# A change to a kernel

A Trainium2 kernel in raw Bass. Each change is traced through the code before it is run; then its result is given, and at the end why.

## The inputs

From the reference program:

~~~python
D_MODEL = 2048
BATCH = 1
SEQ = 256
DEPTH = 1
SSM_WIDTH = D_MODEL // 2
SSM_GROUP = 16
SSM_GROUPS = SSM_WIDTH // SSM_GROUP
SSM_STATE = 64
DT_MIN = 0.001
DT_MAX = 0.1
ATTN_HEADS = 8
HEAD_DIM = 128
ATTN_WIDTH = ATTN_HEADS * HEAD_DIM
MOBA_BLOCK = 256
MOBA_TOPK = 3
Q_BLOCK = 128
REL_BUCKETS = 32
REL_MAX_DIST = 128
D_FF = 4 * D_MODEL
N_MOD = 6
EPS = 1e-6
NEG_INF = -1e30
IN_WIDTH = SSM_WIDTH + 3 * ATTN_WIDTH + 2 * D_MODEL
D_RNN = 2048
N_RNN_BLOCKS = 8
RNN_BLOCK = D_RNN // N_RNN_BLOCKS
CONV_WIDTH = 4
LRU_C = 8.0
N_Q_HEADS = 32
N_KV_HEADS = 4
HEAD_DIM_2 = 64
Q_GROUP = N_Q_HEADS // N_KV_HEADS
WINDOW = 128
ATTN_BLOCK = 128
ROPE_THETA = 10000.0
D_FF_2 = 4 * D_MODEL
RMS_EPS = 1e-6
NEG_INF_2 = -1e30
IN_SPLITS = (D_RNN, D_RNN, N_Q_HEADS * HEAD_DIM_2, N_KV_HEADS * HEAD_DIM_2, N_KV_HEADS * HEAD_DIM_2, D_MODEL, D_MODEL)
IN_OFFSETS = tuple(int(o) for o in np.cumsum(IN_SPLITS)[:-1])
D_IN = int(sum(IN_SPLITS))
_drawn_inputs = setup_inputs
def setup_inputs(seed=0):
    out = dict(first_inputs(seed))
    for name, value in second_inputs(seed + 1).items():
        if name != "x":
            out[name + "_2"] = value
    return out
def setup_inputs(seed=0):
    import zlib
    import numpy as np
    out = dict(_drawn_inputs(seed))
    spreads = {}
    factors = {'rel_bias': 2.681,
     'norm_mix_g': 8.0,
     'ssm_a_re': 64.0,
     'ssm_a_im': 64.0,
     'ssm_log_dt': 64.0,
     'ssm_b_re': 64.0,
     'ssm_b_im': 64.0,
     'ssm_c_re': 64.0,
     'ssm_c_im': 64.0,
     'b_glu': 35.349,
     'norm_mlp_g': 5.078,
     'b_rg_a_2': 61.472,
     'b_rg_x_2': 8.0,
     'attn_sinks_2': 4.004,
     'conv_b_2': 3.519}
    for name, (base, spread) in spreads.items():
        noise = np.random.default_rng([zlib.crc32(name.encode()), seed]).standard_normal(out[name].shape)
        drawn = base * np.exp(spread * noise) if base else spread * noise
        out[name] = __import__('jax').numpy.asarray(drawn.astype(out[name].dtype))
    for name, factor in factors.items():
        out[name] = (out[name] * factor).astype(out[name].dtype)
    return out
~~~

## The kernel

This version passes the check below. Parts that the changes do not touch are left out, as marked.

~~~python
from contextlib import ExitStack
import math
import numpy as np
import concourse.bass as bass
from concourse import mybir
from concourse.alu_op_type import AluOpType as ALU
F32 = mybir.dt.float32
F32R = mybir.dt.float32r
I32 = mybir.dt.int32
ACT = mybir.ActivationFunctionType
AX = mybir.AxisListType.X
P = 128
T = 256
# ... lines 14 to 17 left out
LOOK = 3
# ... lines 19 to 22 left out
LAG = 2
HALF = 128
EARLY = {46: (0,), 49: (1,), 52: (2,), 55: (3,), 59: (4,), 63: (5, 6, 7)}
TAKEN = {49: 0, 52: 1, 55: 2, 58: 3, 61: 4}
NEARLY = 8
NWIDE = 56
SSM0 = 11
STRIDE = 7
ONE_SUM = (1, 3)
MAGIC = 12582912.0
TWO_PI = 2.0 * math.pi
GELU_C = 0.7978845608028654
GELU_A = 0.044715
# ... lines 36 to 41 left out
def bucket_of(n):
    if n < 16:
        return n
    v = np.log(np.float32(n) / np.float32(16)) / np.float32(math.log(128 / 16)) * np.float32(16)
# ... lines 46 to 76 left out
    def one(self):
        self.n += 1
        return self.n
# ... lines 80 to 85 left out
class Operand:
    def __init__(self, R, *blocks):
        self.R, self.blocks = R, blocks
    def hi(self, k, n=1):
        o = self.blocks[k // 8] * 4096 + (k % 8) * T
        return self.R[:, o:o + n * T]
    def lo(self, k, n=1):
        o = self.blocks[k // 8] * 4096 + 2048 + (k % 8) * T
        return self.R[:, o:o + n * T]
# ... lines 95 to 97 left out
class Panel:
    def __init__(self, name, i, first, units, nk, operand, ready, freed, by_token=False):
        self.name, self.i, self.first, self.units, self.nk = name, i, first, units, nk
# ... lines 101 to 104 left out
        self.ids = list(range(first, first + units))
    @property
    def last(self):
        return self.ids[-1]
def phase_tick(p):
    return SSM0 + p + p // STRIDE
# ... lines 111 to 125 left out
def program(nc, ctx, I, out, scr_x, scr_b):
# ... lines 127 to 134 left out
    R = sb("R", [P, 16384], F32R)
    F = sb("F", [P, 21504])
# ... lines 137 to 143 left out
    ss = sb("ss", [P, T])
    rstd = sb("rstd", [P, T])
    aacc = sb("aacc", [P, 1024])
    PS = ctx.enter_context(nc.psum_tensor("PS", [P, 8, 512], F32))
    def fv(off, n):
        return F[:, off:off + n]
    def f3(off, k, n=T):
        return F[:, off:off + k * n].rearrange("p (k n) -> p k n", k=k)
    w2 = lambda n: I[n].rearrange("o a b -> (o a) b")
    rows = lambda n: I[n].rearrange("o (k p) -> (o k) p", p=P)
    XT, GA, GB, U, E0, STG, BB, SW, XN, LB, CT = 0, 0, 4096, 8192, 10240, 12288, 14336, 14336, 17408, 17408, 19456
# ... lines 155 to 163 left out
    lb = F[:, LB:LB + 2048].rearrange("p (c f s) -> p c f s", c=2, f=8)
    ct = F[:, CT:CT + 2048].rearrange("p (c f s) -> p c f s", c=2, f=8)
    ffr = F[:, FFR:FFR + 2048].rearrange("p (r n) -> p r n", r=2)
# ... lines 167 to 171 left out
    col = lambda c, n=16: cols[:, c:c + n]
    dcol = lambda i, n=16: der[:, i, 0:n]
    cact, A1, A2, hbg, spc, hba, hbx, eps = (dcol(i) for i in range(8))
    th_c, lam9, lam10, lamz, lamz2, lamq, eps2, gfp = dcol(8), dcol(9), dcol(10), dcol(11), dcol(12), dcol(13), dcol(14, 1), dcol(15)
    gfc, gpo, gmp, gpl = col(C_GF), col(C_POST), col(C_MPRE), col(C_MPOST)
    pv = lambda i: pw[:, i, :]
    are, aim = col(C_AR, 32), col(C_AI, 32)
# ... lines 179 to 185 stand in the diff
    ptmp16 = fv(16384, 1024).rearrange("p (k n) -> p k n", k=16)
    halves = lambda a: a.rearrange("p c (h n) -> p (c h) n", h=2)
    ebase = (GB, E0)
    cos128, sin128, z_turn, z_first = dt_, th_, a_[:, 0:2], a_[:, 2:4]
    def etable(ft):
        o = ebase[ft // 4] + ft % 4 * 512
        return f3(o, 4, HALF), f3(o + 2048, 4, HALF)
    def e_at(ft):
        return e_done, ft // 4 + 1
# ... lines 195 to 197 left out
    awv = F[:, AW:AW + 3 * 772].rearrange("p (r n) -> p r n", r=3)
    SCALE1 = 128.0 ** -0.5
    aw2 = F[:, 17408:17408 + 2 * 1600].rearrange("p (r n) -> p r n", r=2)
    cosb, sinb, nz, zz = (fv(ROT + i * 256, 256) for i in range(4))
    invf = part[:, 0:1]
    Ot, Xt = (F[:, o:o + 4096].rearrange("p (i n) -> p i n", i=2) for o in (O, 14336))
# ... lines 204 to 207 left out
    nb = lambda v, k=4: v.unsqueeze(1).broadcast_to([P, k, T])
    h, yg, ys, ya, mg, h2, hid = (Operand(R, *b) for b in ((0, 1), (2,), (0,), (3,), (1, 2), (0, 3), (1, 2)))
# ... lines 210 to 216 left out
    v_own, a_own, g_own = sem("v_own"), sem("a_own"), sem("g_own")
    vt, at, gt_ = Tally(), Tally(), Tally()
# ... lines 219 to 230 left out
    evac_v = {n: sem("v_" + n) for n in ("ps", "pa", "res1", "res2", "hid", "conv", "rp", "ap", "o")}
    e_done = sem("e_done")
    bu_done, rot_done, scan_done, z_used, post_done, y_done = (sem(n) for n in (
        "bu_done", "rot_done", "scan_done", "z_used", "post_done", "y_done"))
    gelu_v, gelu_a, yg_ready = sem("gelu_v"), sem("gelu_a"), sem("yg_ready")
# ... lines 236 to 256 left out
    panels, unit_src, panel_of = [], [], []
    def panel(name, i, W, k0, nkt, c0, operand, ready, freed, by_token=False):
        v = W.rearrange("(k p) n -> p k n", p=P)
        x = Panel(name, i, len(unit_src), nkt // 2, 2, operand, ready, freed, by_token)
        for u in range(nkt // 2):
            unit_src.append(v[:, k0 + 2 * u:k0 + 2 * u + 2, c0:c0 + 512])
            panel_of.append(x)
        panels.append(x)
        return x
    def rg_panel(name, p, W, freed):
# ... lines 267 to 269 left out
        panel_of.append(x)
        panels.append(x)
# ... lines 272 to 276 left out
    unit_src, panel_of = [unit_src[n] for n in turns], [panel_of[n] for n in turns]
    for x in panels:
        x.ids = [n for n in range(16) if panel_of[n] is x]
# ... lines 280 to 285 left out
    for i in range(2):
        panel("glu", i, w2("w_glu"), 0, 8, i * 512, yg, lambda k: (yg_ready, k + 1), (ys_ready, i + 1))
    for i in range(4):
        panel("ps", i, w2("w_proj_ssm"), 0, 8, i * 512, ys, lambda k: (ys_ready, k // 4 + 1), (evac_v["ps"], i + 1))
    for i in range(4):
        panel("pa", i, w2("w_proj_attn"), 0, 8, i * 512, ya, lambda k: (ya_ready, k + 1), (evac_v["pa"], i + 1))
# ... lines 292 to 325 left out
    assert len(unit_src) == NW
    end_of = {(x.name, x.i): x.last for x in panels}
    ends = {x.last: x for x in panels}
    place = {id(x): n for n, x in enumerate(panels)}
    for x in panels:
# ... lines 331 to 334 left out
        else:
            x.bank = 2 * (place[id(x)] % 2)
# ... lines 337 to 339 left out
    units = []
    acc_groups = [(1, 0), (1, 1), (2, 0), (2, 1), (3, 0), (3, 1), (4, 0), (4, 1), (5, 0), (5, 1)]
    def ada_src(g, q, kt):
        return wada[kt * P:(kt + 1) * P, g * D + q * 1024:g * D + q * 1024 + 1024].rearrange("p (k n) -> p k n", k=1)
    def weight_unit(n):
        return "w", n, 4 if panel_of[n].nk == 4 else 2, unit_src[n]
    for a in range(NADA):
        kt, q = a % 32 // 2, a // 32
        units.append(("acc", 16 * q + kt, 1, ada_src(1, q, kt)) if a % 2 == 0 else ("row", 16 * q + kt, 1, ada_src(0, q, kt)))
        units += [weight_unit(n) for n in EARLY.get(a, ())]
    NSTART = len(units)
    extra = [("acc", 32 + 16 * n + kt, 1, ada_src(g, q, kt)) for n, (g, q) in enumerate(acc_groups[2:]) for kt in range(16)]
    xs_, ys_ = zip(*ADAP)
    resume = 0
    for n in range(NEARLY, NW):
        units.append(weight_unit(n))
        while extra and n >= resume and 128 - len(extra) < int(np.interp(n, xs_, ys_)):
            units.append(extra.pop(0))
            if len(extra) % 16 == 0:
                resume = n + 2 + LAG
    assert not extra
    at_unit = {u[1]: j for j, u in enumerate(units) if u[0] == "w"}
    at_ada = [j for j, u in enumerate(units[:NSTART]) if u[0] != "w"]
    TICKS = []
    for a in range(NADA):
        TICKS += [a - NADA] + ([TAKEN[a]] if a in TAKEN else [])
    TICKS += range(len(TAKEN), NW)
    def prepared(n):
        if n < 0:
            return [at_ada[n + NADA]] + [at_unit[i] for i in EARLY.get(n + NADA, ())[:2]]
        if n < len(TAKEN):
            return []
        if n == len(TAKEN):
            return range(at_unit[NEARLY - 2] + 1, at_unit[n + LOOK] + 1)
        first = at_unit[min(n - 1 + LOOK, NW - 1)] + 1
        return range(first, at_unit[min(n + LOOK, NW - 1)] + 1)
    acc_tick = {units[j][1]: n for n in TICKS for j in prepared(n) if units[j][0] == "acc"}
    close_tick = [-32, len(TAKEN)] + [acc_tick[16 * g + 15] + LAG for g in range(2, 10)]
    phase_of = [n - SSM0 - (n - SSM0) // (STRIDE + 1) for n in close_tick]
    close_bank = [6 if 7 <= p < 79 and (p - 7) % 16 >= 8 else 7 for p in phase_of]
    close_bank[:2] = [4, 4]
    row_bank, row_close_bank = (0, 7), (2, 5)
    norm_bank, rstd1 = (1, 5), PS[:, 4, T:2 * T]
    def slot(j):
        return j % STAGES if j < NWIDE else j % RAWN
    users = [[j for j in range(len(units)) if slot(j) == i] for i in range(STAGES)]
    nth = {j: n for u in users for n, j in enumerate(u)}
    def words(j):
        i = slot(j)
        return raw[:, i, :] if i < RAWN else fv(E0 + 1024 * (i - RAWN), 1024)
    def before(j):
        return users[slot(j)][nth[j] - 1] if nth[j] else None
    def consumed(j):
        kind, n = units[j][0], units[j][1]
# ... lines 394 to 396 left out
    def modacc_at(g, q):
        return modacc, acc_groups.index((g, q)) + 1
    def sync_program():
        for j, (kind, n, nk, src) in enumerate(units):
# ... lines 401 to 410 left out
    ROW_CLOSE, NORM1 = [-31, len(TAKEN)], [-27, len(TAKEN) + 1]
    def tensor_program():
        free = {b: (h_ready, 8) if b < 4 else None for b in range(8)}
        def wait_bank(b):
            if free[b] is not None:
                pe.wait_ge(*free[b])
# ... lines 417 to 428 left out
        def x_turn():
# ... lines 430 to 432 left out
            for f2 in range(8):
# ... lines 434 to 441 left out
                free[bank] = (x_copied, f2 + 1)
                if f2 % 2:
                    yield
        def stats(point, src, made, read, bank=4):
# ... lines 446 to 449 left out
            free[bank] = read
        def stats_by_tile(point, ahead, first, read):
# ... lines 452 to 454 left out
            pe.matmul(PS[:, 4, 0:T], ones[:, :], ss[:, :], start=True, stop=False)
# ... lines 456 to 459 left out
            free[4] = read
        def x_sums():
# ... lines 462 to 470 left out
            free[4] = a_once.at("std1")
# ... lines 472 to 483 left out
        def row_close(q):
# ... lines 485 to 494 left out
            if q:
                for bank in (4, 5, 6, 7):
                    free[bank] = (h_ready, 16)
            yield
        def acc_close(g, bank):
# ... lines 500 to 505 left out
            free[bank] = (modacc, g + 1)
            yield
        def matrices():
            xh2 = F[:, 15360:16384].rearrange("p (f s) -> p f s", f=8)
# ... lines 510 to 512 left out
            for ci in range(2):
# ... lines 514 to 516 left out
                for half in range(2):
# ... lines 518 to 522 left out
                    free[5 + half] = (m_copied, n)
                    yield
            pe.wait_ge(c_masked, 1)
            for ci in range(2):
                for half in range(2):
# ... lines 528 to 532 left out
                    free[5 + half] = (m_copied, n)
                    yield
        def ssm():
            pe.wait_ge(m_copied, 8)
            for i in range(36):
                if i < 32:
                    ft, j = i // 4, i % 4
                    if i % 16 == 0:
                        pe.wait_ge(evac_a["u"], i // 16 + 1)
                    wait_bank(4 + i % 2)
                    rs = slice(32 * j, 32 * j + 32)
# ... lines 544 to 550 stand in the diff
                    ft, j = r // 4, r % 4
                    yb = 6 + ft % 2
                    pe.wait_ge(post_done, r + 1)
                    if j == 0:
                        wait_bank(yb)
                    for ci in range(2):
                        t = pe.matmul(PS[32 * j:32 * j + 32, yb, 0:T], ct[:, ci, ft, 32 * j:32 * j + 32], sv_[r % 2][:, ci, :],
                                      start=(ci == 0), stop=(ci == 1))
                    t.then_inc(y_done, 1)
                    free[yb] = (gelu_v, 3 * ft + 1)
                yield from ssm_pause(2 * i + 1)
        def bias_tiles():
            pe.wait_ge(bias_in, 16 * 9)
            for i in range(4):
                wait_bank(4 + i % 2)
                pe.matmul(PS[:, 4 + i % 2, :], fv(AW + 2320, P), fv(AW + i * 512, 512), start=True, stop=True).then_inc(bh_done, 1)
                free[4 + i % 2] = (bh_copied, i + 1)
                yield
        def turn_v(g):
            pe.wait_ge(evac_a["v"], g + 1)
            for i in range(2):
# ... lines 572 to 575 left out
                free[7] = (v_copied, 2 * g + i + 1)
                yield
        def head(hd):
# ... lines 579 to 598 left out
            free[ba] = (ya_ready, hd + 1)
            yield
        def stats3():
# ... lines 602 to 604 left out
            stats("stat3b", ss[:, :], (n_sum, SQ_WO), a_once.at("std3b"), 5)
        def swap_halves(i, n, dst):
# ... lines 607 to 613 left out
            free[4] = free[5] = (q_v, 3 * i + 1)
            yield
        def turn_v2():
# ... lines 617 to 622 left out
            free[6] = (v_copied, 5)
            yield
        def pair(pr):
# ... lines 626 to 631 left out
            for x in range(2):
                hs = slice(64 * x, 64 * x + 64)
                wait_bank(ba[x])
                pe.matmul(PS[:, ba[x], 0:256], F[hs, qt + 128:qt + 256], F[hs, KK + kv * T:KK + kv * T + T], start=True, stop=True)
                t = pe.matmul(PS[:, ba[x], 256:384], F[hs, qt:qt + 128], F[hs, KK + kv * T:KK + kv * T + 128], start=True, stop=True)
# ... lines 637 to 656 left out
            free[ba[0]] = free[ba[1]] = (o2_copied, pr + 1)
            yield
        def stats4b():
            pe.wait_ge(n_sum, SQ_END)
            wait_bank(4)
            for i in range(2):
                t = pe.matmul(PS[:, 4, i:i + 1], ss[:, i * P:i * P + P], ones[:, 0:1], start=True, stop=True)
            t.then_inc(p_once.sem, 1)
            free[4] = v_once.at("rs4")
            yield
        def turn_x():
            pe.wait_ge(n_sum, SQ_END)
            for j in range(8):
# ... lines 670 to 675 left out
                free[bank] = (f_copied, j + 1)
                yield
        def main(n):
            if n < 0:
# ... lines 680 to 682 left out
                if units[j][0] == "row":
                    row_matmuls(units[j][1], j)
                return
            x = panel_of[n]
            u = x.ids.index(n)
            if u == 0:
                mine = range(x.bank, x.bank + x.banks)
                for b in mine:
                    if b == x.bank or free[b] != free[b - 1]:
                        wait_bank(b)
                for b in mine:
                    free[b] = x.freed
# ... lines 695 to 705 left out
            for c, k, m in todo:
# ... lines 707 to 710 left out
                end = u == x.units - 1 and (c, k, m) == [t for t in todo if t[2] == m][-1]
                first = u == 0 and bank not in begun
                begun.add(bank)
                if x.two_sums:
                    pe.matmul(PS[:, bank, :].rearrange("p (h n) -> p h n", h=2), whi[:, s, c:c + P], x.operand.both(k),
                              start=first, stop=end, skip_group_check=True)
                    t = pe.matmul(PS[:, bank, 0:T], wlo[:, s, c:c + P], x.operand.hi(k), start=False, stop=end, skip_group_check=True)
                    continue
                o = PS[:, bank, (m % 2) * T:(m % 2) * T + T]
                pe.matmul(o, whi[:, s, c:c + P], x.operand.hi(k), start=first, stop=False, skip_group_check=True)
                pe.matmul(o, whi[:, s, c:c + P], x.operand.lo(k), start=False, stop=False, skip_group_check=True)
                t = pe.matmul(o, wlo[:, s, c:c + P], x.operand.hi(k), start=False, stop=end, skip_group_check=True)
            t.then_inc(unit_done, 1)
        def unit_by_token(x, u, s):
            for kk in range(2):
# ... lines 726 to 728 left out
                for i in range(2):
                    o, first, end = PS[:, x.bank + i, :], k == 0, k == 2 * x.units - 1
                    hi, lo = (a[:, i * P:i * P + P] for a in (x.operand.hi(k), x.operand.lo(k)))
                    pe.matmul(o, hi, whi[:, s, w], start=first, stop=False)
                    pe.matmul(o, lo, whi[:, s, w], start=False, stop=False)
                    t = pe.matmul(o, hi, wlo[:, s, w], start=False, stop=end)
            t.then_inc(unit_done, 1)
        def side(n):
# ... lines 737 to 746 left out
            if n == SSM0:
                new.append(ssm())
            for g, t in enumerate(close_tick):
# ... lines 750 to 779 left out
    def vector_program():
# ... lines 781 to 789 left out
        def widened():
            v.wait_ge(small_in, 16 * 18)
            v.tensor_copy(S3[64:96, :].rearrange("p (s n) -> p s n", s=2),
                          ldt[64:96, :].unsqueeze(2).broadcast_to([32, 2, 64])).then_inc(v_once.sem, 1)
# ... lines 794 to 819 left out
        def inverse(std):
            v.wait_ge(*a_once.at(std))
            v.reciprocal(rstd[:, :], rstd[:, :]).then_inc(v_once.sem, 1)
        def parameters():
# ... lines 824 to 853 left out
            v.tensor_tensor(d_, d_, g_, ALU.subtract).then_inc(v_own, 1)
# ... lines 855 to 887 left out
        def matrices():
            xh = F[:, 15360:16384].rearrange("p (t s q) -> p t s q", t=32, s=2)
            m_ = fv(18432, 1024).rearrange("p (c t q) -> p c t q", c=2, t=32)
            bc = lambda x: x.unsqueeze(2).broadcast_to([P, 32, 16])
            bre, bim = (bsr[:, i, :].rearrange("p (t q) -> p t q", t=32) for i in range(2))
            spread = F[:, CT:CT + 2048].rearrange("p (c f s n) -> p c f s n", c=2, f=8, s=2)
# ... lines 894 to 904 left out
            for ci in range(2):
                a, b, op = ((bre, bim, ALU.subtract), (bim, bre, ALU.add))[ci]
# ... lines 907 to 923 left out
        def norm1(q):
# ... lines 925 to 928 left out
            if q == 0:
                v.wait_ge(*a_once.at("std1"))
                v.reciprocal(rstd1, rstd[:, :]).then_inc(v_once.sem, 1)
# ... lines 932 to 935 left out
            for n in range(10):
                if n > 1:
                    k = 8 * q + n - 2
                    v.wait_ge(n1_hi, k + 1)
                    v.scalar_tensor_tensor(h.lo(k), tile(k), mod[:, k:k + 1], h.hi(k).bitcast(F32),
                                           ALU.add, ALU.subtract).then_inc(h_ready, 1)
# ... lines 942 to 948 left out
        def modulation(kind, g):
            o = 8 * g if kind == "row" else acc_groups[g][0] * 16 + acc_groups[g][1] * 8
            two = lambda a: a.rearrange("p (h c) -> p h c", h=2)
            b = row_close_bank[g] if kind == "row" else close_bank[g]
# ... lines 953 to 957 left out
        def ssm():
            for i in range(36):
                k = i - 1
                if 0 <= k < 32:
                    ft, j, bank = k // 4, k % 4, 4 + k % 2
                    Ec, Es = etable(ft)
                    cc, sn = Ec[:, j, :], Es[:, j, :]
                    z = zz_[k % 2]
                    bu = PS[:, bank, :].rearrange("p (c n) -> p c n", c=2)
# ... lines 967 to 993 stand in the diff
                    for c, op in ((0, ALU.subtract), (1, ALU.add)):
                        t = v.scalar_tensor_tensor(z_first[:, c:c + 1], z[:, c, HALF - 1:HALF], cos128[:, k:k + 1],
                                                   z_turn[:, 1 - c:2 - c], ALU.mult, op)
# ... lines 997 to 1008 stand in the diff
            v.scalar_tensor_tensor(x, u3[:, ft, :], cols[:, C_SD + ft:C_SD + ft + 1], PS[:, yb, 0:T], ALU.mult, ALU.add).then_inc(gelu_v, 1)
# ... lines 1010 to 1026 stand in the diff
            yield
            v.wait_ge(sc_done, hd + 1)
            v.wait_ge(bh_copied, 4)
            if hd > 2:
                v.wait_ge(av_done, hd - 2)
            v.scalar_tensor_tensor(s_[:, 0:256], PS[:, ba, 0:256], SCALE1, bh[:, hd, :], ALU.mult, ALU.add).then_inc(v_own, 1)
            first = vt.one()
            v.scalar_tensor_tensor(s_[:, 256:384], PS[:, ba, 256:384], SCALE1, bh[:, hd, 128:256], ALU.mult, ALU.add).then_inc(v_own, 1)
# ... lines 1035 to 1049 left out
            v.tensor_tensor(ya.lo(hd), PS[:, ba, 0:256], ya.hi(hd).bitcast(F32), ALU.subtract).then_inc(ya_ready, 1)
        def glu(p, x):
# ... lines 1052 to 1054 left out
            for half in range(2):
# ... lines 1056 to 1059 left out
                v.tensor_tensor(t_, yg.hi(k, 2).bitcast(F32), yg.lo(k, 2).bitcast(F32), ALU.add).then_inc(v_own, 1)
# ... lines 1061 to 1063 left out
            v.scalar_tensor_tensor(ys.lo(4 * p, 4), full, 0.5, ys.hi(4 * p, 4).bitcast(F32), ALU.mult, ALU.subtract).then_inc(ys_ready, 1)
# ... lines 1065 to 1072 left out
        def gate2(x, off, off1, done, made, op, n0):
# ... lines 1074 to 1081 left out
            v.scalar_tensor_tensor(op.lo(4 * x.i, 4), g, 0.5, op.hi(4 * x.i, 4).bitcast(F32), ALU.mult, ALU.subtract).then_inc(mg_ready, 1)
# ... lines 1083 to 1103 left out
        def add_squares(p, n0):
            sq = sqt.rearrange("p (k n) -> p n k", k=4)
            v.wait_ge(n_sq, n0 + p + 1)
            if p == 0:
                v.tensor_reduce(ss[:, :], sq, AX, ALU.add).then_inc(n_sum, 1)
            else:
# ... lines 1110 to 1112 left out
                v.tensor_tensor(ss[:, :], ss[:, :], sumt, ALU.add).then_inc(n_sum, 1)
        def norm2():
# ... lines 1115 to 1118 left out
            for n in range(10):
                if n < 8:
                    for q in (2 * n, 2 * n + 1):
                        if q > 5:
                            v.wait_ge(h2_ready, q - 5)
                        v.scalar_tensor_tensor(strip(q), xr3[:, q, :], A2[:, q:q + 1], rstd[:, :], ALU.mult, ALU.mult).then_inc(n_scaled, 1)
                if n > 1:
                    for q in (2 * n - 4, 2 * n - 3):
                        v.wait_ge(n_hi, q + 1)
                        v.scalar_tensor_tensor(h2.lo(q), strip(q), mod[:, 48 + q:49 + q], h2.hi(q).bitcast(F32),
                                               ALU.add, ALU.subtract).then_inc(h2_ready, 1)
                if n > 4:
                    yield
        def hidden(x, op):
# ... lines 1133 to 1143 left out
            v.tensor_tensor(op.lo(k, 4), r, op.hi(k, 4).bitcast(F32), ALU.subtract).then_inc(hid_ready, 1)
# ... lines 1145 to 1160 left out
        def before_norm3(p):
            yield
            yield
            for m in range(4):
                k = 4 * p + m
                v.wait_ge(hu_hi, k + 1)
                v.scalar_tensor_tensor(HU.lo(k), xr3[:, k, :], gfp[:, k:k + 1], HU.hi(k).bitcast(F32), ALU.mult, ALU.subtract).then_inc(hu_ready, 1)
# ... lines 1168 to 1184 left out
            v.scalar_tensor_tensor(ss2, ss[:, :], 1e-6, ss2, ALU.mult, ALU.add).then_inc(v_once.sem, 1)
# ... lines 1186 to 1190 left out
            for n in range(10):
                if n < 8:
                    for q in (2 * n, 2 * n + 1):
                        if q > 5:
                            v.wait_ge(H_ready, q - 5)
                        v.scalar_tensor_tensor(strip(q), xr3[:, q, :], gfp[:, q:q + 1], rstd[:, :], ALU.mult, ALU.mult).then_inc(n3_scaled, 1)
                if n > 1:
                    for q in (2 * n - 4, 2 * n - 3):
                        v.wait_ge(n3_hi, q + 1)
                        v.tensor_tensor(H.lo(q), strip(q), H.hi(q).bitcast(F32), ALU.subtract).then_inc(H_ready, 1)
# ... lines 1201 to 1211 left out
        def convolve(x):
# ... lines 1213 to 1215 left out
            if p < 2:
                v.wait_ge(*v_once.at("rstd3"))
                f_ = g3(full)
                v.tensor_tensor(f_, f_, nb(rstd[:, :]), ALU.mult).then_inc(conv_s, 1)
# ... lines 1220 to 1235 left out
            v.tensor_tensor(xc.lo(4 * p, 4), fv(XC + 1024 * p, 1024), xc.hi(4 * p, 4).bitcast(F32), ALU.subtract).then_inc(xc_ready, 1)
# ... lines 1237 to 1269 left out
        def gelu2(p):
            g, y = gY, fv(AWK2, 1024)
            v.wait_ge(yr_a, 3 * p + 1)
            v.tensor_scalar(g, g, GELU_A, 1.0, ALU.mult, ALU.add).then_inc(v_own, 1)
# ... lines 1274 to 1285 left out
            v.tensor_tensor(xc.lo(4 * p, 4), g, xc.hi(4 * p, 4).bitcast(F32), ALU.subtract).then_inc(yr_ready, 1)
# ... lines 1287 to 1351 left out
        def merged(i):
            yield
            v.wait_ge(YA_hi, i + 1)
            v.tensor_tensor(YA.lo(4 * i, 4), fv(Q2 + 1024 * i, 1024), YA.hi(4 * i, 4).bitcast(F32), ALU.subtract).then_inc(YA_ready, 1)
        def added_o(x):
# ... lines 1357 to 1366 left out
            if x.i == 15:
                v.wait_ge(evac_v["o"], 16)
                v.wait_ge(gpl_in, 16)
                v.tensor_tensor(og3, o, gplb[:, 1536:2048].unsqueeze(1).broadcast_to([P, 2, 512]), ALU.mult).then_inc(o3_scaled, 1)
# ... lines 1371 to 1375 left out
        def norm4():
# ... lines 1377 to 1379 left out
            def scaled(p):
                o = f3(O + 1024 * p, 4)
                v.wait_ge(evac_a["wo"], p + 1)
                v.tensor_tensor(o, o, nb(rstd[:, :]), ALU.mult).then_inc(n4_v, 1)
            def low(p):
                for k in range(4 * p, 4 * p + 4):
                    v.wait_ge(n4_hi, k + 1)
                    v.scalar_tensor_tensor(H2.lo(k), xr3[:, k, :], gmp[:, k:k + 1], H2.hi(k).bitcast(F32),
                                           ALU.mult, ALU.subtract).then_inc(H2_ready, 1)
            v.wait_ge(evac_a["wo"], 1)
            for k in range(4):
                v.tensor_tensor(O3[:, k, :], O3[:, k, :], rstd[:, :], ALU.mult).then_inc(v_own, 1)
# ... lines 1392 to 1454 left out
        def main(n):
            if n == -NADA:
                setup()
            for j in prepared(n):
                kind, i = units[j][0], units[j][1]
                if kind == "acc":
                    partial_sum(i, j)
                elif kind == "w":
                    v.wait_ge(hi_done, i + 1)
                    v.tensor_tensor(wlo[:, i % SPN, :], words(j), whi[:, i % SPN, :].bitcast(F32), ALU.subtract).then_inc(lo_done, 1)
        def side(n):
# ... lines 1466 to 1474 left out
            for g, t in enumerate(close_tick):
# ... lines 1476 to 1479 left out
            if n in NORM1:
                new.append(norm1(NORM1.index(n)))
            if n == SSM0:
                new.append(ssm())
            new += [gelu(ft) for ft in range(8) if n == phase_tick(14 + 8 * ft)]
# ... lines 1485 to 1501 left out
        def evacuation(x):
            i = x.i
            if x.name == "glu":
                return [glu(i, x)]
            if x.name == "ps":
                return [gate1(x, GA, evac_v["ps"])]
            if x.name == "pa":
                return [gate2(x, GB, GA, evac_v["pa"], evac_v["ps"], mg, 0)]
# ... lines 1510 to 1538 left out
    def scalar_program():
        a = act
        def setup():
# ... lines 1542 to 1557 left out
            a.activation(der[:, 14, 1:2], eps[:, 0:1], ACT.Tanh)
            a.wait_ge(*p_once.at("c"))
            a.activation(th_c, PS[:, 6, 0:16], ACT.Tanh, scale=0.5).then_inc(a_once.sem, 1)
# ... lines 1561 to 1574 left out
            a.activation(ec, th_, ACT.Sin, scale=0.5).then_inc(a_once.sem, 1)
# ... lines 1576 to 1583 left out
        def x_copies():
# ... lines 1585 to 1593 left out
            for p in range(4):
                if p:
                    a.wait_ge(sq_used, p)
                a.activation(fv(9216, 1024), fv(XT + p * 1024, 1024), ACT.Square).then_inc(sq_done, 1)
                yield
                yield
        def deviation(point):
            made = {"std1": (sq_used, 4), "std2": p_once.at("stat2"), "std4": p_once.at("stat4")}[point]
            a.wait_ge(*made)
            a.activation(rstd[:, :], PS[:, 4, 0:T], ACT.Sqrt, scale=1.0 / D, bias=eps[:, 0:1]).then_inc(a_once.sem, 1)
# ... lines 1604 to 1628 left out
        def norm1(q):
            for n in range(8):
                k = 8 * q + n
                a.wait_ge(n1_scaled, k + 1)
                a.activation(h.hi(k), PS[:, norm_bank[q] + n % 3, 0:T], ACT.Identity, bias=mod[:, k:k + 1]).then_inc(n1_hi, 1)
                if q == 0 and n % 2:
                    yield
        def banks(x):
            return PS[:, x.bank:x.bank + 2, :].rearrange("p a n -> p (a n)")
        def copied(x, dst, done):
            a.wait_ge(*passed(x.name, x.i))
            a.copy(dst, banks(x)).then_inc(done, 1)
        def tanh_half(x, dst, done):
# ... lines 1642 to 1658 stand in the diff
                a.copy(fv(BH + i * 512, 512), PS[:, 4 + i % 2, :]).then_inc(bh_copied, 1)
                yield
        def turned_v(g):
            for i in range(2):
                a.wait_ge(v_turned, 2 * g + i + 1)
                a.copy(vn[:, i, g * 512:g * 512 + 512], PS[:, 7, :]).then_inc(v_copied, 1)
                yield
        def head(hd):
# ... lines 1667 to 1680 left out
            a.activation(ya.hi(hd), PS[:, ba, 0:256], ACT.Copy).then_inc(ya_hi, 1)
        def glu(p, x):
            full = banks(x)
            a.wait_ge(*passed("glu", p))
            for m in range(4):
                k = 4 * p + m
                f = full[:, m * T:m * T + T]
                t = a.activation(f, f, ACT.Tanh, scale=0.5, bias=hbg[:, k:k + 1])
            t.then_inc(glu_t, 1)
            for half in range(2):
                a.wait_ge(glu_v, 2 * p + half + 1)
                a.activation(ys.hi(4 * p + 2 * half, 2), full[:, half * 512:half * 512 + 512], ACT.Copy, scale=0.5).then_inc(glu_hi, 1)
        def gate_hi(x, off, op, n0):
            a.wait_ge(mg_sum, n0 + x.i + 1)
            a.activation(op.hi(4 * x.i, 4), fv(off + 1024 * x.i, 1024), ACT.Copy, scale=0.5).then_inc(mg_hi, 1)
        def squares(src, n0, p):
# ... lines 1697 to 1700 left out
            a.activation(sqt, src, ACT.Square).then_inc(n_sq, 1)
        def last_squares(src, made):
            for m in range(4):
                if m < len(made):
                    a.wait_ge(*made[m])
                a.activation(sqt[:, m * T:m * T + T], src[:, m * T:m * T + T], ACT.Square).then_inc(last_sq, 1)
        def warm_sqrt():
            a.activation(der[:, 14, 1:2], eps[:, 0:1], ACT.Sqrt)
        def norm2():
            deviation("std2")
            a.wait_ge(*modacc_at(3, 1))
            for n in range(10):
                if 0 < n < 9:
                    for q in (2 * n - 2, 2 * n - 1):
                        a.wait_ge(n_scaled, q + 1)
                        a.activation(h2.hi(q), strip(q), ACT.Identity, bias=mod[:, 48 + q:49 + q]).then_inc(n_hi, 1)
                if n > 4:
                    yield
        def hidden(x, op, name2):
# ... lines 1720 to 1733 left out
            a.activation(op.hi(4 * (j % 4), 4), r, ACT.Copy).then_inc(hid_hi, 1)
        def rope_sines():
            a.wait_ge(*v_once.at("angle2"))
            a.activation(cosb, sinb, ACT.Sin, scale=0.5)
            a.activation(sinb, sinb, ACT.Sin).then_inc(a_once.sem, 1)
            warm_sqrt()
        def before_norm3(p):
# ... lines 1741 to 1744 left out
            for m in range(4):
                k = 4 * p + m
                a.activation(HU.hi(k), xr3[:, k, :], ACT.Copy, scale=gfp[:, k:k + 1]).then_inc(hu_hi, 1)
# ... lines 1748 to 1751 left out
            for m in range(4):
                k = 4 * p + m
                t = a.activation(sqt[:, m * T:m * T + T], xr3[:, k, :], ACT.Square, scale=gfc[:, k:k + 1])
# ... lines 1755 to 1760 left out
            a.activation(rstd[:, :], PS[:, 4, 0:T], ACT.Sqrt, scale=1.0 / D, bias=eps2).then_inc(a_once.sem, 1)
            a.wait_ge(*p_once.at("stat3b"))
            a.activation(r1, PS[:, 5, 0:T], ACT.Sqrt, scale=1.0 / D, bias=eps[:, 0:1]).then_inc(a_once.sem, 1)
            yield
            for n in range(10):
                if 0 < n < 9:
                    for q in (2 * n - 2, 2 * n - 1):
                        a.wait_ge(n3_scaled, q + 1)
                        a.activation(H.hi(q), strip(q), ACT.Copy).then_inc(n3_hi, 1)
                yield
        def convolve(x):
# ... lines 1772 to 1778 left out
            for m in range(4):
                k = 4 * p + m
                t = a.activation(xc3[:, k, :], full[:, m * T:m * T + T], ACT.Identity, scale=cols[:, C_CW + 48 + k:C_CW + 49 + k],
# ... lines 1782 to 1787 left out
            a.activation(xc.hi(4 * p, 4), fv(XC + 1024 * p, 1024), ACT.Copy).then_inc(xc_hi, 1)
        def gate_a(x):
# ... lines 1790 to 1793 left out
            for m in range(4):
                k = 4 * p + m
                t = a.activation(gA[:, m * T:m * T + T], full[:, m * T:m * T + T], ACT.Tanh, scale=0.5, bias=hba[:, k:k + 1])
# ... lines 1797 to 1799 left out
            a.activation(gM, gA, ACT.Tanh, scale=-1.0)
            a.activation(gA, gA, ACT.Exp).then_inc(a_own, 1)
            a.wait_ge(a_own, at.one())
            a.activation(gX, gA, ACT.Square).then_inc(ra_a, 1)
# ... lines 1804 to 1807 left out
        def gate_x(x):
# ... lines 1809 to 1811 left out
            for m in range(4):
                k = 4 * p + m
                t = a.activation(gX[:, m * T:m * T + T], full[:, m * T:m * T + T], ACT.Tanh, scale=0.5, bias=hbx[:, k:k + 1])
            t.then_inc(rx_a, 1)
        def gelu2(x):
# ... lines 1817 to 1821 left out
            a.activation(gY, full, ACT.Square).then_inc(yr_a, 1)
            yield
            a.wait_ge(yr_v, 2 * p + 1)
            a.activation(gY, gY, ACT.Tanh, scale=GELU_C).then_inc(yr_a, 1)
# ... lines 1826 to 1828 left out
            a.activation(xc.hi(4 * p, 4), gY, ACT.Copy).then_inc(yr_a, 1)
# ... lines 1830 to 1864 left out
        def merged(i):
            a.wait_ge(o2_copied, 4 * i + 4)
            a.wait_ge(*passed("rp", 3))
            a.activation(YA.hi(4 * i, 4), fv(Q2 + 1024 * i, 1024), ACT.Copy).then_inc(YA_hi, 1)
# ... lines 1869 to 1881 left out
        def norm4():
            deviation("std4")
            def high(p):
                if p:
                    a.wait_ge(n4_add, p)
                for k in range(4 * p, 4 * p + 4):
                    if p == 0:
                        a.wait_ge(n4_v, k + 1)
                    a.activation(H2.hi(k), xr3[:, k, :], ACT.Copy, scale=gmp[:, k:k + 1]).then_inc(n4_hi, 1)
# ... lines 1891 to 1915 left out
        def finale():
            a.wait_ge(*v_once.at("ms"))
            a.activation(rsf, rsf, ACT.Sqrt, scale=1.0 / D, bias=eps[:, 0:1]).then_inc(a_once.sem, 1)
        def main(n):
            if n == -NADA:
                setup()
            for j in prepared(n):
                if units[j][0] == "w":
# ... lines 1924 to 1927 left out
                    a.activation(whi[:, i % SPN, :], words(j), ACT.Copy).then_inc(hi_done, 1)
# ... lines 1929 to 2040 left out
    def pool_program():
# ... lines 2042 to 2046 left out
        def e_tables():
            for half in range(2):
# ... lines 2049 to 2059 left out
                g.tensor_copy(Es[:, :, 1:2], es[:, tt:tt + 16].unsqueeze(2)).then_inc(g_own, 1)
                for e in range(7):
# ... lines 2062 to 2072 left out
                    g.tensor_tensor(c1, c1, A, ALU.subtract).then_inc(g_own, 1)
# ... lines 2074 to 2092 left out
        def ssm():
            for i in range(36):
                m = i - 2
                if 0 <= m < 32:
                    ft = m // 4
# ... lines 2098 to 2100 left out
                    g.wait_ge(scan_done, m + 1)
# ... lines 2102 to 2105 left out
                    g.tensor_tensor(halves(ptmp2), z_, snb, ALU.mult).then_inc(z_used, 1)
# ... lines 2107 to 2133 left out
        def last_weight():
            g.wait_ge(evac_a["wo"], 4)
            g.dma_start(gplb, I["norm_mlp_post_2"][0:1, :].broadcast_to([P, D])).then_inc(gpl_in, 16)
        def scaled_o(x):
# ... lines 2138 to 2141 left out
            g.tensor_tensor(Ot[:, :, c], Ot[:, :, c], gplb[:, c].unsqueeze(1).broadcast_to([P, 2, 512]), ALU.mult).then_inc(f_scaled, 1)
# ... lines 2143 to 2184 left out
~~~

## The check

Each version is built for the chip and then run in the instruction-level simulator with its race detector on. The run must end, and the outputs must be finite and agree with the reference within bounds. A version can fail by a data race, a semaphore race, a deadlock, NaN or inf, wrong values, a read of memory that it has not written, or a refusal by the build. The simulator fills memory that was never written with NaN and refuses most reads of bytes that still belong to an earlier tile.

## Change 1, to the kernel above

~~~diff
--- before.py
+++ after.py
@@ -179,7 +179,6 @@
     rs2, rs4, rsf, sqs = pw[:, 0, 0:2], pw[:, 0, 2:4], pw[:, 0, 4:6], pw[:, 1, 0:8]
     mag, ec, es, fr, fi = (pv(i) for i in range(5))
     dt_, th_, a_, b_, c_, d_, g_ = (pv(i) for i in range(5, 12))
-    wA = F[:, SW:SW + 512].rearrange("p (c n) -> p c n", c=2)
     zz_ = [F[:, SW + 512 * i:SW + 512 * i + 512].rearrange("p (c n) -> p c n", c=2) for i in (1, 2)]
     sv_ = [F[:, SW + 512 * i:SW + 512 * i + 512].rearrange("p (c n) -> p c n", c=2) for i in (3, 4)]
     ptmp2 = fv(SW + 2560, 512).rearrange("p (c n) -> p c n", c=2)
@@ -544,7 +543,7 @@
                     for ci in range(2):
                         t = pe.matmul(PS[:, 4 + i % 2, ci * T:ci * T + T], lb[rs, ci, ft, :], u3[rs, ft, :], start=True, stop=True)
                     t.then_inc(bu_done, 1)
-                    free[4 + i % 2] = (rot_done, i + 1)
+                    free[4 + i % 2] = (scan_done, i + 1)
                 yield from ssm_pause(2 * i)
                 r = i - 3
                 if 0 <= r < 32:
@@ -967,27 +966,26 @@
                     if j == 0:
                         v.wait_ge(*e_at(ft))
                     v.wait_ge(bu_done, k + 1)
-                    if k > 0:
-                        v.wait_ge(scan_done, k)
                     if k > 1:
                         v.wait_ge(z_used, k - 1)
-                    b4, w4, z4 = halves(bu), halves(wA), halves(z)
-                    v.tensor_tensor(w4, b4, cc.unsqueeze(1).broadcast_to([P, 4, HALF]), ALU.mult)
+                    b4, z4 = halves(bu), halves(z)
                     sn2 = sn.unsqueeze(1).broadcast_to([P, 2, HALF])
                     v.tensor_tensor(z4[:, 0:2, :], b4[:, 2:4, :], sn2, ALU.mult)
                     v.tensor_tensor(z4[:, 2:4, :], b4[:, 0:2, :], sn2, ALU.mult).then_inc(rot_done, 1)
+                    v.wait_ge(rot_done, 2 * k + 1)
+                    v.tensor_tensor(b4, b4, cc.unsqueeze(1).broadcast_to([P, 4, HALF]), ALU.mult).then_inc(rot_done, 1)
                 yield from ssm_pause(2 * i)
                 if 0 <= k < 32:
-                    v.wait_ge(rot_done, k + 1)
-                    v.tensor_tensor(wA[:, 0, :], wA[:, 0, :], z[:, 0, :], ALU.add).then_inc(v_own, 1)
+                    v.wait_ge(rot_done, 2 * k + 2)
+                    v.tensor_tensor(bu[:, 0, :], bu[:, 0, :], z[:, 0, :], ALU.add).then_inc(v_own, 1)
                     first = vt.one()
-                    v.tensor_tensor(wA[:, 1, :], wA[:, 1, :], z[:, 1, :], ALU.subtract).then_inc(v_own, 1)
+                    v.tensor_tensor(bu[:, 1, :], bu[:, 1, :], z[:, 1, :], ALU.subtract).then_inc(v_own, 1)
                     second = vt.one()
                     decay = mag[:, k:k + 1].broadcast_to([P, HALF])
                     v.wait_ge(v_own, first)
-                    v.tensor_tensor_scan(z[:, 0, 0:HALF], decay, wA[:, 0, 0:HALF], 0.0, ALU.mult, ALU.add)
+                    v.tensor_tensor_scan(z[:, 0, 0:HALF], decay, bu[:, 0, 0:HALF], 0.0, ALU.mult, ALU.add)
                     v.wait_ge(v_own, second)
-                    v.tensor_tensor_scan(z[:, 1, 0:HALF], decay, wA[:, 1, 0:HALF], 0.0, ALU.mult, ALU.add).then_inc(v_own, 1)
+                    v.tensor_tensor_scan(z[:, 1, 0:HALF], decay, bu[:, 1, 0:HALF], 0.0, ALU.mult, ALU.add).then_inc(v_own, 1)
                     v.wait_ge(v_own, vt.one())
                     v.tensor_scalar(z_turn, z[:, :, HALF - 1], sin128[:, k:k + 1], None, ALU.mult).then_inc(v_own, 1)
                     v.wait_ge(v_own, vt.one())
@@ -997,12 +995,12 @@
                     t.then_inc(v_own, 1)
                     v.wait_ge(v_own, vt.one())
                     for c in range(2):
-                        t = v.tensor_tensor_scan(z[:, c, HALF:T], decay, wA[:, c, HALF:T], z_first[:, c:c + 1], ALU.mult, ALU.add)
+                        t = v.tensor_tensor_scan(z[:, c, HALF:T], decay, bu[:, c, HALF:T], z_first[:, c:c + 1], ALU.mult, ALU.add)
                     t.then_inc(scan_done, 1)
                 yield from ssm_pause(2 * i + 1)
         def gelu(ft):
-            x, g = ss[:, :], rstd[:, :]
             yb = 6 + ft % 2
+            x, g = ss[:, :], PS[:, yb, T:2 * T]
             v.wait_ge(y_done, 4 * ft + 4)
             if ft:
                 v.wait_ge(yg_ready, ft)
@@ -1010,17 +1008,15 @@
             yield
             yield
             v.wait_ge(gelu_a, 3 * ft + 1)
-            v.tensor_scalar(g, g, GELU_A, 1.0, ALU.mult, ALU.add).then_inc(v_own, 1)
-            v.wait_ge(v_own, vt.one())
-            v.tensor_tensor(g, g, x, ALU.mult).then_inc(gelu_v, 1)
+            v.scalar_tensor_tensor(g, g, 1.0, x, ALU.add, ALU.mult).then_inc(gelu_v, 1)
             yield
             yield
             v.wait_ge(gelu_a, 3 * ft + 2)
-            v.scalar_tensor_tensor(x, g, 1.0, x, ALU.add, ALU.mult).then_inc(gelu_v, 1)
+            v.scalar_tensor_tensor(g, g, 1.0, x, ALU.add, ALU.mult).then_inc(gelu_v, 1)
             yield
             yield
             v.wait_ge(gelu_a, 3 * ft + 3)
-            v.scalar_tensor_tensor(yg.lo(ft), x, 0.5, yg.hi(ft).bitcast(F32), ALU.mult, ALU.subtract).then_inc(yg_ready, 1)
+            v.scalar_tensor_tensor(yg.lo(ft), g, 0.5, yg.hi(ft).bitcast(F32), ALU.mult, ALU.subtract).then_inc(yg_ready, 1)
         def head(hd):
             w, ba = awv[:, hd % 3, :], 4 + hd % 3
             s_, mx, sm = w[:, 0:384], w[:, 768:770], w[:, 770:772]
@@ -1642,17 +1638,18 @@
             a.wait_ge(*passed(x.name, x.i))
             a.activation(dst, banks(x), ACT.Tanh, scale=0.5).then_inc(done, 1)
         def gelu(ft):
+            g = PS[:, 6 + ft % 2, T:2 * T]
             yield
             a.wait_ge(gelu_v, 3 * ft + 1)
-            a.activation(rstd[:, :], ss[:, :], ACT.Square).then_inc(gelu_a, 1)
+            a.activation(g, ss[:, :], ACT.Square, scale=math.sqrt(GELU_A)).then_inc(gelu_a, 1)
             yield
             yield
             a.wait_ge(gelu_v, 3 * ft + 2)
-            a.activation(rstd[:, :], rstd[:, :], ACT.Tanh, scale=GELU_C).then_inc(gelu_a, 1)
+            a.activation(g, g, ACT.Tanh, scale=GELU_C).then_inc(gelu_a, 1)
             yield
             yield
             a.wait_ge(gelu_v, 3 * ft + 3)
-            a.activation(yg.hi(ft), ss[:, :], ACT.Copy, scale=0.5).then_inc(gelu_a, 1)
+            a.activation(yg.hi(ft), g, ACT.Copy, scale=0.5).then_inc(gelu_a, 1)
         def bias_tiles():
             for i in range(4):
                 a.wait_ge(bh_done, i + 1)
~~~

### Trace

1. The diff, in order.
   - `wA` in SBUF is dropped.
   - In `tensor_program`, `free[4 + i % 2]` becomes `(scan_done, i + 1)`.
   - In vector `ssm`, the wait on `scan_done, k` goes. The cosine product is written in place into `bu` (PSUM bank 4 or 5), and `rot_done` rises by 2 per k.
   - The scans read `bu`.
   - In `gelu` on both engines, `g` moves from `rstd` to `PS[:, yb, T:2 * T]`, bank 6 or 7. GELU_A moves into the Square's scale, and the last product goes to `g` instead of `x`.

2. Operands. Does any VectorE instruction now take two PSUM tensors? The z products take `b4` (PSUM) and `sn2` (SBUF). The in-place product takes `b4` and `cc`, and the adds take `bu` and `z`. The scans take `decay` and `bu`, the gelu steps `g` and `x` (which is `ss`), and the last one `g` and `yg.hi`. Each has one PSUM tensor, all PSUM writes are fp32, and GpSimd receives no PSUM operand. The limit of one PSUM tensor input, stated by the Trainium skill's PSUM page, is kept.

3. In-place order. At k=0, the two z products read both halves of `bu` and the second raises `rot_done` to 1. `v.wait_ge(rot_done, 2 * k + 1)` waits for 1, then the product writes `b4` and makes 2. The adds wait for 2. At k=1 the values are 3 and 4; at k=31 they are 63 and 64. The first z product carries no increment, but VectorE is strict FIFO by the PSUM page and the second follows it. The printed waits agree with the new count. Other users of `rot_done`, if any, are in left-out lines.

4. The removed `scan_done, k` wait. Does it expose `z_first` or `z_turn`? For k, `z_first` is rewritten after waits on `rot_done` 2k+2 and on several `v_own` values, all posted by vector instructions behind the scans of k-1. Those scans are therefore finished. `z` itself is still held by `z_used, k - 1`. This closes.

5. Banks 4 and 5. PE at i=2 rewrites bank 4 and waits for `scan_done` 1, posted after k=0's last scan of `bu`. At i=31, bank 5 waits for 30, which is k=29. Does this lock? Vector's k=29 needs `bu_done` 30, issued at PE's i=29, before that wait. Pool's needs run behind `scan_done`. No cycle appears in the printed lines. The users after the loop inherit 31 and 32, and both are reached.

6. Gelu arithmetic. Square with scale sqrt(A) gives A·x². `(g + 1) * x` gives x + A·x³. Tanh takes GELU_C, then `(g + 1) * x`, and half of it is stored as hi and lo. This matches the old formula. `g` is written by ScalarE's Square before any read of it. `x` is rewritten for ft+1 only after `yg_ready, ft`.

7. Lifetime of bank 6 or 7. Formerly the only gelu access to bank `yb` was the first read of y, and `free[yb] = (gelu_v, 3 * ft + 1)` marks that read. Now ScalarE and VectorE use columns 256 to 511 until `gelu_a` 3ft+3 and `yg_ready` ft+1. The free mark is unchanged. Which PE writes can follow in that bank?

8. First candidate: y of ft+2. For ft=0 that is r=8, i=11, PE phases 22 and 23. `wait_bank(6)` alone asks only for `gelu_v` 1. But PE has already waited, for the bu matmul of i=11, on `scan_done` 10 (k=9). Vector issues that scan in iteration 10, second half, phase 21. `gelu(0)` starts at `phase_tick(14)` and has six yields, so it ends by about phase 20, ahead of that scan in the queue. Its last operation also waited for `gelu_a` 3. If the pauses follow the phases as `phase_tick` suggests, this pair is ordered indirectly.

9. Second candidate: `acc_close(g, bank)`, whose banks come from `close_bank = [6 if 7 <= p < 79 and (p - 7) % 16 >= 8 else 7 ...]`.
   - For p from 7 to 14 the close uses bank 7 while y of ft=0 fills bank 6.
   - For p from 15 to 22 the close uses bank 6. That is exactly when `gelu(0)`, phases 14 to 20, keeps `g` in bank 6.
   - For p from 23 to 30 the close uses bank 7, while `gelu(1)` from phase 22 keeps `g` there.
   - For p from 63 to 70 it is bank 6 with `gelu(6)` from 62, and from 71 it is bank 7 with `gelu(7)` from 70.
   
   The alternation was laid out so that a bank is free as soon as y has been read. The new `g` occupies the same bank that the close takes.

10. Does anything order them? Take p=16, i=8. PE has waited for `scan_done` 7, which is k=6, vector phase 15. The `gelu_v` 2 and 3 steps and the Tanh and Copy lie in later phases. The bank mark is `gelu_v` 1, met at phase 14. The accumulation that a close needs comes from `partial_sum` at `acc_tick`, `LAG` ticks earlier, so it does not cover gelu either. The body of `acc_close` is mostly left out, but its printed end `free[bank] = (modacc, g + 1)` shows that it owns the bank. `modulation` then reads `close_bank[g]` on VectorE, with ScalarE's gelu steps possibly in the same bank.

11. Do disjoint columns save it? The PSUM page says that two engines in one bank and quadrant collide whichever columns they touch. `g` spans all 128 partitions, so every quadrant is in play. Safe phases are roughly the last two of each eight. Eight closes are spread by `ADAP`, whose values are left out, so the exact phases cannot be computed. The range `7 <= p < 79` in the formula shows that closes are expected there.

12. A similar smaller question is `turn_v`, which takes bank 7: could `gelu(7)` still hold `g` then? Its start tick is not printed.

13. Forecast. The ssm part closes, and the gelu arithmetic is right. The fault likely to be met first is an `acc_close` matmul in bank 6 or 7 beside ScalarE or VectorE work on `g`, ordered only by the first gelu read. It depends on close ticks that are not printed, so some chance of passing remains.

Verdict before the run: it fails with a data race (chance of passing: 33 in 100).

### Result

The version failed with a data race.

~~~text
PsumBankConflict: PSUM bank conflict (core 0): PE WRITE(PS) and the earlier Activation READ(PS) both use PSUM bank 7, partitions 0-31, and nothing orders them: the earlier instruction is Activation instruction #192 and engine PE is only synchronized with Activation instructions through #190.
Prior Instruction I-32011 : ACT Activation wait:S[gelu_v]>=18 out=[dt.float32r@R_set+9472:[[16384, 128], [1, 256]]] in=[dt.float32@PS_set+3840:[[4096, 128], [1, 256]], 0, 0.5, 0] func=ActivationFunctionType.Copy  update:S[gelu_a]++1
Current Instruction I-4992 :  PE Matmult wait:S[gelu_v]>=16 out=[dt.float32@PS_set+3584:[[4096, 128], [1, 1]]] in=[dt.float32@ones_set:[[128, 128], [1, 1]], dt.float32@aacc_set:[[1024, 128], [1, 128]]] start_tensor_calc=True stop_tensor_calc=True tile_size=(128, 128) tile_position=(0, 0) 
~~~

## Trying a fix

Steps 9 to 11 found this. With ft = 5, the Activation Copy (gelu_v>=18) reads PS offset 3840, bank 7 columns 256 onward; the aacc Matmult (gelu_v>=16) writes offset 3584. Delaying that close might risk deadlock with bu_done, so g leaves the bank here: rstd served it before.

~~~diff
--- before.py
+++ after.py
@@ -1001,5 +1001,5 @@
         def gelu(ft):
             yb = 6 + ft % 2
-            x, g = ss[:, :], PS[:, yb, T:2 * T]
+            x, g = ss[:, :], rstd[:, :]
             v.wait_ge(y_done, 4 * ft + 4)
             if ft:
@@ -1639,5 +1639,5 @@
             a.activation(dst, banks(x), ACT.Tanh, scale=0.5).then_inc(done, 1)
         def gelu(ft):
-            g = PS[:, 6 + ft % 2, T:2 * T]
+            g = rstd[:, :]
             yield
             a.wait_ge(gelu_v, 3 * ft + 1)
~~~

After the patch the only gelu access to bank 6 or 7 is the first read of y, which the mark gelu_v 3ft+1 covers for closes, y and turn_v alike. The in-place bu, the shorter formula and the result in g stay. rstd now lives until yg_ready, slightly longer than before, but gelu of ft+1 waits for yg_ready first, and the next printed writer outside gelu is much later. Left-out users of rot_done, which now reaches 64, remain the main risk. Chance of passing: 88 in 100.

The patched version passed the check.

The pass confirms that the `aacc` matmul no longer meets an unordered access of `gelu(5)` in bank 7, where only the first read of y is left, and that the in-place `bu` and `rot_done` up to 64 hold in the simulator; the patched version was not run on a chip. The patch cures the fault without a new wait. It gives up `g` in PSUM, so `rstd` is occupied again. The deadlock feared from delaying the close stays a guess.

## Why change 1 failed

The deciding rule stands in the message and on the Trainium skill's PSUM page: two engines must not share a bank and quadrant at once, even in disjoint columns. Before the change `g` lay in SBUF (`rstd`), so `free[yb] = (gelu_v, 3 * ft + 1)`, the mark of the only gelu access, was enough for the same `close_bank` line. Should they overlap, a chip raises `PSUM_COLLISION` and the read may return wrong data, so it can be harmed.

The trace in hindsight. The forecast of the trace was right. Steps 7, 9 and 10 decided it and hold. Step 6 gives one count too low: by `if ft: v.wait_ge(yg_ready, ft)`, `x` is rewritten for ft+1 only after `yg_ready` ft+1, so its conclusion stands. Recounted, phases 55 to 62 give bank 7, while `gelu(5)` starts at phase 54 and ends about 60. Step 8 rested on pauses following phases, and steps 10 and 11 on the left-out body of `acc_close` and the unseen `ADAP`; the result settles that a matmul on `aacc`, likely a close, does fall there, and its printed wait is `gelu_v` 16. The message does not settle step 12's doubt about `turn_v`, whose start tick is not printed. In the patched version `g` is back in `rstd`, so a mark met after the first read of y no longer releases bank 7 too early for it.

To carry over. When a scratch value moves from SBUF into the unused columns of a PSUM bank, recheck every mark that frees that bank. The next user of the same bank and quadrant must be ordered against every access to the scratch on every other engine, by that mark or by another wait, since disjoint columns do not separate engines.
